# Re-timing of the per-head attention stages across the projection steps, and of the copy of the queries out of PSUM, on the scalar, vector and tensor engines

A Trainium2 kernel in raw Bass, reviewed for correctness before it was run.

## The reference

~~~python
import math
import jax
import jax.numpy as jnp
from jax import lax
import numpy as np
D_MODEL = 2048
BATCH = 1
SEQ = 256
DEPTH = 2
N_A = DEPTH // 2
N_B = DEPTH - N_A
EXPAND = 2
D_INNER = EXPAND * D_MODEL
SSM_HEAD_DIM = 64
N_SSM_HEADS = D_INNER // SSM_HEAD_DIM
D_STATE = 128
N_GROUPS = 8
HEADS_PER_GROUP = N_SSM_HEADS // N_GROUPS
CONV_W = 4
CONV_DIM = D_INNER + 2 * N_GROUPS * D_STATE
IN_DIM = D_INNER + CONV_DIM + N_SSM_HEADS
CHUNK = 128
DIFF_HEAD_DIM = 64
N_DIFF_HEADS = D_MODEL // (2 * DIFF_HEAD_DIM)
Q_BLOCK = 128
NUM_BUCKETS = 32
MAX_DISTANCE = 128
D_FF = 4 * D_MODEL
NORM_EPS = 1e-6
kernel_name = "yoco_mamba2_diffattn_block"
def rms_norm(x, w, eps=NORM_EPS):
    xf = x.astype(jnp.float32)
    y = xf * lax.rsqrt(jnp.mean(xf * xf, axis=-1, keepdims=True) + eps)
    return (y * w.astype(jnp.float32)).astype(x.dtype)
def sq_relu_mlp(u, w1, w2):
    return jnp.square(jax.nn.relu(u @ w1)) @ w2
def causal_depthwise_conv(x, w, b):
    out = lax.conv_general_dilated(
        x, w[:, None, :], window_strides=(1,), padding=[(CONV_W - 1, 0)],
        dimension_numbers=("NWC", "WIO", "NWC"), feature_group_count=x.shape[-1])
    return out + b
def ssd_chunked_scan(xs, dt, A, Bm, Cm):
    bsz, L = xs.shape[0], xs.shape[1]
    nc = L // CHUNK
    def to_chunks(t):
        return jnp.moveaxis(t.reshape((bsz, nc, CHUNK) + t.shape[2:]), 1, 0)
    causal = jnp.tril(jnp.ones((CHUNK, CHUNK), dtype=bool))[None, :, :, None, None]
    def step(state, inp):
        x, d, b, c = inp
        a = d * A
        cum = jnp.cumsum(a, axis=1)
        seg = cum[:, :, None] - cum[:, None, :]
        decay = jnp.where(causal, jnp.exp(jnp.where(causal, seg, 0.0)), 0.0)
        cb = jnp.einsum("bign,bjgn->bijg", c, b)
        y_intra = jnp.einsum("bijg,bijgr,bjgr,bjgrp->bigrp", cb, decay, d, x)
        y_inter = jnp.einsum("bign,bgrpn,bigr->bigrp", c, state, jnp.exp(cum))
        to_end = jnp.exp(cum[:, -1:] - cum) * d
        new_state = (state * jnp.exp(cum[:, -1])[..., None, None]
                     + jnp.einsum("bjgn,bjgr,bjgrp->bgrpn", b, to_end, x))
        return new_state, y_intra + y_inter
    state0 = jnp.zeros((bsz, N_GROUPS, HEADS_PER_GROUP, SSM_HEAD_DIM, D_STATE), jnp.float32)
    _, ys = lax.scan(step, state0, (to_chunks(xs), to_chunks(dt), to_chunks(Bm), to_chunks(Cm)))
    return jnp.moveaxis(ys, 0, 1).reshape(xs.shape)
def mamba2_mixer(u, in_proj, conv_w, conv_b, dt_bias, A_log, D_skip, gate_norm_w, out_proj):
    bsz, L, _ = u.shape
    zxbcdt = u @ in_proj
    z = zxbcdt[..., :D_INNER]
    xbc = zxbcdt[..., D_INNER:D_INNER + CONV_DIM]
    dt_raw = zxbcdt[..., D_INNER + CONV_DIM:]
    xbc = jax.nn.silu(causal_depthwise_conv(xbc, conv_w, conv_b))
    xs = xbc[..., :D_INNER].astype(jnp.float32).reshape(bsz, L, N_GROUPS, HEADS_PER_GROUP, SSM_HEAD_DIM)
    Bm = xbc[..., D_INNER:D_INNER + N_GROUPS * D_STATE].astype(jnp.float32).reshape(bsz, L, N_GROUPS, D_STATE)
    Cm = xbc[..., D_INNER + N_GROUPS * D_STATE:].astype(jnp.float32).reshape(bsz, L, N_GROUPS, D_STATE)
    dt = jax.nn.softplus(dt_raw.astype(jnp.float32) + dt_bias.astype(jnp.float32))
    dt = dt.reshape(bsz, L, N_GROUPS, HEADS_PER_GROUP)
    A = -jnp.exp(A_log.astype(jnp.float32)).reshape(N_GROUPS, HEADS_PER_GROUP)
    y = ssd_chunked_scan(xs, dt, A, Bm, Cm)
    y = y + D_skip.astype(jnp.float32).reshape(N_GROUPS, HEADS_PER_GROUP)[:, :, None] * xs
    y = y.reshape(bsz, L, D_INNER)
    g = y * jax.nn.silu(z.astype(jnp.float32))
    g = g.reshape(bsz, L, N_GROUPS, D_INNER // N_GROUPS)
    g = g * lax.rsqrt(jnp.mean(g * g, axis=-1, keepdims=True) + 1e-5)
    g = g.reshape(bsz, L, D_INNER) * gate_norm_w.astype(jnp.float32)
    return g.astype(u.dtype) @ out_proj
def t5_causal_bucket(dist):
    n = jnp.maximum(dist, 0)
    max_exact = NUM_BUCKETS // 2
    nf = jnp.maximum(n, 1).astype(jnp.float32)
    large = max_exact + (jnp.log(nf / max_exact) / math.log(MAX_DISTANCE / max_exact)
                         * (NUM_BUCKETS - max_exact)).astype(jnp.int32)
    large = jnp.minimum(large, NUM_BUCKETS - 1)
    return jnp.where(n < max_exact, n, large)
def diff_attention(u, k, v, w_q, lq1, lk1, lq2, lk2, subln_w, out_proj, rel_bias, lambda_init):
    bsz, S, _ = u.shape
    q = (u @ w_q).reshape(bsz, S, N_DIFF_HEADS, 2, DIFF_HEAD_DIM)
    lam = (jnp.exp(jnp.sum(lq1.astype(jnp.float32) * lk1.astype(jnp.float32)))
           - jnp.exp(jnp.sum(lq2.astype(jnp.float32) * lk2.astype(jnp.float32)))
           + lambda_init)
    scale = DIFF_HEAD_DIM ** -0.5
    kpos = jnp.arange(S, dtype=jnp.int32)
    def block(i):
        start = i * Q_BLOCK
        qb = lax.dynamic_slice_in_dim(q, start, Q_BLOCK, axis=1)
        logits = jnp.einsum("bqhcd,bkhcd->bhcqk", qb, k).astype(jnp.float32) * scale
        qpos = start + jnp.arange(Q_BLOCK, dtype=jnp.int32)
        dist = qpos[:, None] - kpos[None, :]
        bias = jnp.transpose(rel_bias[t5_causal_bucket(dist)], (2, 0, 1))
        logits = logits + bias.astype(jnp.float32)[None, :, None]
        logits = jnp.where((dist >= 0)[None, None, None], logits, -jnp.inf)
        p = jax.nn.softmax(logits, axis=-1)
        attn = p[:, :, 0] - lam * p[:, :, 1]
        return jnp.einsum("bhqk,bkhe->bqhe", attn.astype(v.dtype), v)
    o = lax.map(block, jnp.arange(S // Q_BLOCK))
    o = jnp.moveaxis(o, 0, 1).reshape(bsz, S, N_DIFF_HEADS, 2 * DIFF_HEAD_DIM)
    o = rms_norm(o, subln_w, eps=1e-5) * (1.0 - lambda_init)
    return o.reshape(bsz, S, D_MODEL) @ out_proj
def setup_inputs(seed: int = 0) -> dict:
    key = jax.random.key(seed)
    ks = jax.random.split(key, 32)
    f32 = jnp.float32
    def nrm(k, shape, fan_in):
        return jax.random.normal(k, shape, f32) * (fan_in ** -0.5)
    def gain(k, shape):
        return 1.0 + 0.05 * jax.random.normal(k, shape, f32)
    x = jax.random.normal(ks[0], (BATCH, SEQ, D_MODEL), f32)
    a_in_proj = nrm(ks[1], (N_A, D_MODEL, IN_DIM), D_MODEL)
    a_conv_w = nrm(ks[2], (N_A, CONV_W, CONV_DIM), CONV_W)
    a_conv_b = 0.01 * jax.random.normal(ks[3], (N_A, CONV_DIM), f32)
    dt0 = jnp.exp(jax.random.uniform(ks[4], (N_A, N_SSM_HEADS), f32, math.log(1e-3), math.log(1e-1)))
    a_dt_bias = dt0 + jnp.log(-jnp.expm1(-dt0))
    a_A_log = jnp.log(jax.random.uniform(ks[5], (N_A, N_SSM_HEADS), f32, 1.0, 16.0))
    a_D = gain(ks[6], (N_A, N_SSM_HEADS))
    a_gate_norm_w = gain(ks[7], (N_A, D_INNER))
    a_out_proj = nrm(ks[8], (N_A, D_INNER, D_MODEL), D_INNER)
    kv_norm_w = gain(ks[9], (D_MODEL,))
    w_k = nrm(ks[10], (D_MODEL, N_DIFF_HEADS * 2 * DIFF_HEAD_DIM), D_MODEL)
    w_v = nrm(ks[11], (D_MODEL, N_DIFF_HEADS * 2 * DIFF_HEAD_DIM), D_MODEL)
    rel_bias = 0.5 * jax.random.normal(ks[12], (NUM_BUCKETS, N_DIFF_HEADS), f32)
    b_w_q = nrm(ks[13], (N_B, D_MODEL, N_DIFF_HEADS * 2 * DIFF_HEAD_DIM), D_MODEL)
    b_lambda_q1 = 0.1 * jax.random.normal(ks[14], (N_B, DIFF_HEAD_DIM), f32)
    b_lambda_k1 = 0.1 * jax.random.normal(ks[15], (N_B, DIFF_HEAD_DIM), f32)
    b_lambda_q2 = 0.1 * jax.random.normal(ks[16], (N_B, DIFF_HEAD_DIM), f32)
    b_lambda_k2 = 0.1 * jax.random.normal(ks[17], (N_B, DIFF_HEAD_DIM), f32)
    b_subln_w = gain(ks[18], (N_B, 2 * DIFF_HEAD_DIM))
    b_out_proj = nrm(ks[19], (N_B, D_MODEL, D_MODEL), D_MODEL)
    norm_pre_mix = gain(ks[20], (DEPTH, D_MODEL))
    norm_post_mix = gain(ks[21], (DEPTH, D_MODEL))
    norm_pre_mlp = gain(ks[22], (DEPTH, D_MODEL))
    norm_post_mlp = gain(ks[23], (DEPTH, D_MODEL))
    mlp_w1 = nrm(ks[24], (DEPTH, D_MODEL, D_FF), D_MODEL)
    mlp_w2 = nrm(ks[25], (DEPTH, D_FF, D_MODEL), D_FF)
    return {
        "x": x,
        "a_in_proj": a_in_proj, "a_conv_w": a_conv_w, "a_conv_b": a_conv_b,
        "a_dt_bias": a_dt_bias, "a_A_log": a_A_log, "a_D": a_D,
        "a_gate_norm_w": a_gate_norm_w, "a_out_proj": a_out_proj,
        "kv_norm_w": kv_norm_w, "w_k": w_k, "w_v": w_v, "rel_bias": rel_bias,
        "b_w_q": b_w_q, "b_lambda_q1": b_lambda_q1, "b_lambda_k1": b_lambda_k1,
        "b_lambda_q2": b_lambda_q2, "b_lambda_k2": b_lambda_k2,
        "b_subln_w": b_subln_w, "b_out_proj": b_out_proj,
        "norm_pre_mix": norm_pre_mix, "norm_post_mix": norm_post_mix,
        "norm_pre_mlp": norm_pre_mlp, "norm_post_mlp": norm_post_mlp,
        "mlp_w1": mlp_w1, "mlp_w2": mlp_w2,
    }
def reference(x, a_in_proj, a_conv_w, a_conv_b, a_dt_bias, a_A_log, a_D, a_gate_norm_w, a_out_proj,
              kv_norm_w, w_k, w_v, rel_bias,
              b_w_q, b_lambda_q1, b_lambda_k1, b_lambda_q2, b_lambda_k2, b_subln_w, b_out_proj,
              norm_pre_mix, norm_post_mix, norm_pre_mlp, norm_post_mlp, mlp_w1, mlp_w2):
    bsz, S, _ = x.shape
    h = x
    k_shared = None
    v_shared = None
    for l in range(DEPTH):
        u = rms_norm(h, norm_pre_mix[l])
        if l < N_A:
            mix = mamba2_mixer(u, a_in_proj[l], a_conv_w[l], a_conv_b[l], a_dt_bias[l], a_A_log[l],
                               a_D[l], a_gate_norm_w[l], a_out_proj[l])
        else:
            if l == N_A:
                kv_in = rms_norm(h, kv_norm_w)
                k_shared = (kv_in @ w_k).reshape(bsz, S, N_DIFF_HEADS, 2, DIFF_HEAD_DIM)
                v_shared = (kv_in @ w_v).reshape(bsz, S, N_DIFF_HEADS, 2 * DIFF_HEAD_DIM)
            j = l - N_A
            lambda_init = 0.8 - 0.6 * math.exp(-0.3 * l)
            mix = diff_attention(u, k_shared, v_shared, b_w_q[j], b_lambda_q1[j], b_lambda_k1[j],
                                 b_lambda_q2[j], b_lambda_k2[j], b_subln_w[j], b_out_proj[j],
                                 rel_bias, lambda_init)
        h = h + rms_norm(mix, norm_post_mix[l])
        m = sq_relu_mlp(rms_norm(h, norm_pre_mlp[l]), mlp_w1[l], mlp_w2[l])
        h = h + rms_norm(m, norm_post_mlp[l])
    return h
_drawn_inputs = setup_inputs
def setup_inputs(seed=0):
    import zlib
    import numpy as np
    out = dict(_drawn_inputs(seed))
    spreads = {}
    factors = {'a_conv_b': 4.878, 'b_lambda_q1': 200.0, 'b_lambda_q2': 4.089}
    for name, (base, spread) in spreads.items():
        noise = np.random.default_rng([zlib.crc32(name.encode()), seed]).standard_normal(out[name].shape)
        drawn = base * np.exp(spread * noise) if base else spread * noise
        out[name] = jnp.asarray(drawn.astype(out[name].dtype))
    for name, factor in factors.items():
        out[name] = (out[name] * factor).astype(out[name].dtype)
    return out
~~~

## The kernel before

This version gave wrong values:

~~~text
output 0 (1, 256, 2048): relative error 1.032e-01 (under 2e-2 is asked for); farthest at (0, 21, 1388): 1.7749766111373901 for 0.23370015621185303
~~~

Parts that the change does not touch are left out, as marked.

~~~python
from contextlib import ExitStack
import numpy as np
import concourse.bass as bass
from concourse import mybir
F32 = mybir.dt.float32
F32R = mybir.dt.float32r
I32 = mybir.dt.int32
BF16 = mybir.dt.bfloat16
ALU = mybir.AluOpType
ACT = mybir.ActivationFunctionType
AX = mybir.AxisListType.X
P = 128
D = 2048
S = 256
MT = S // P
DI = 2 * D
G = 8
R = 8
PD = 64
NS = 128
NH = G * R
TAPS = 4
# ... lines 23 to 26 left out
HEADS = 16
HG = 4
QG = HEADS // HG
DH = 64
FF = 4 * D
BLK = 512
KT = D // P
NT = D // BLK
PIECES = 4
BUCKETS = 32
MAX_DISTANCE = 128
LAMBDA_INIT = 0.8 - 0.6 * float(np.exp(-0.3))
MASKED = -1.0e30
LEAD = 4
SLAB = 1024
SMALL_LOADS = 10
RING = 4
# ... lines 44 to 68 left out
        assert per % LEAD == 0 and per % RING == 0
        n = self.first + k
        slab = Slab(n, n + t * per)
        slab.arrived += t * (16 * per // RING)
        return slab
    def features(self, b):
        return self.ready0 + self.per_block * (b + 1)
def above(value, floor=0):
    return not isinstance(value, int) or value > floor
class Tally:
    def __init__(self, engine, sem):
        self.engine, self.sem, self.base, self.k, self.at = engine, sem, 0, 0, 0
    def mark(self, ins):
        ins.then_inc(self.sem, 1)
        self.k += 1
    def wait(self, back=0):
        self.engine.wait_ge(self.sem, self.at + self.k - back)
    def enter(self, t, per):
        self.base, self.k = self.base + self.k, 0
        self.at = self.base + t * per
    def leave(self, trips, per):
        assert self.k == per, f"{self.k} marks in the loop body, not {per}"
        self.base, self.k = self.base + per * trips, 0
        self.at = self.base
def column_bcast(ap, n):
    return ap.unsqueeze(2).to_broadcast([ap.shape[0], ap.shape[1], n])
def piece(n):
    return slice(n * D // PIECES, (n + 1) * D // PIECES)
def build(nc, w, out):
    mix = Phase(1 + 20 + 7 * 28 + 8, G, None)
    mlp0 = Phase(8 + 7 * 32 + 24, FF // BLK, mix)
    att = Phase(24 + 3 * 32 + 8, QG, mlp0, per_block=HG)
    mlp1 = Phase(8 + 7 * 32 + 24, FF // BLK, att)
    in_proj, out_proj = w["a_in_proj"][0], w["a_out_proj"][0]
    w_q, w_k, w_v, o_proj = w["b_w_q"][0], w["w_k"], w["w_v"], w["b_out_proj"][0]
    def units(*names):
        return [(n, i) for n, c in names for i in range(c)]
    MIX_FIRST = units(("xs", 8), ("bc", 4), ("z", 8))
    MIX_BODY = units(("xs", 8), ("bc", 4), ("acc", 8), ("z", 8))
    ACC = units(("acc", 8))
    MLP_FIRST = units(("up", 8))
    MLP_BODY = units(("up1", 8), ("acc0", 8), ("up0", 8), ("acc1", 8))
    MLP_LAST = units(("up1", 8), ("acc0", 8), ("acc1", 8))
    ATT_FIRST = units(("q", 8), ("k", 8), ("v", 8))
    ATT_BODY = units(("q", 8), ("k", 8), ("v", 8), ("acc", 8))
    SPREAD = {True: ("z", 3), False: ("acc", 7)}
    STATE = {True: ("z", 6), False: ("z", 3)}
    SILU_BC = {True: ("z", 0), False: ("acc", 0)}
    LAST_AT = (0, 2, 4, 6)
    HEAD_AT = (0, 3, 5, 8)
    DECAY = {True: ("z", 4), False: ("acc", 3)}
    INTRA = {True: ("z", 4), False: ("acc", 7)}
    ctx = ExitStack()
    with ctx:
        def sb(name, shape, dt=F32, stack=ctx):
            return stack.enter_context(nc.sbuf_tensor(name, shape, dt))
        def sem(name):
            return ctx.enter_context(nc.semaphore(name))
        h = sb("h", [P, MT, D])
        y = sb("y", [P, MT, D])
        raw = sb("raw", [P, RING, SLAB])
        whi = sb("whi", [P, LEAD, SLAB], F32R)
        wlo = sb("wlo", [P, LEAD, SLAB], F32R)
        xhi = sb("xhi", [P, KT, S], F32R)
        xlo = sb("xlo", [P, KT, S], F32R)
        bhi = [sb("bhi0", [P, 4, S], F32R)]
        blo = [sb("blo0", [P, 4, S], F32R)]
        postw = sb("postw", [P, D])
        junk = sb("junk", [P, MT, D], BF16)
        ident = sb("ident", [P, P])
        par = sb("par", [P, 4 * P])
        subw = sb("subw", [P, 1])
        diag = sb("diag", [P, MT, P])
        part = sb("part", [P, MT, NT + PIECES])
        ssy, ssh = part[:, :, 0:NT], part[:, :, NT:]
        stat = sb("stat", [P, 24])
        sum_y, sum_h, rsy, rsh, ssg, rsg, ssa, rsa, rs_x, rs_h, rs_a = (stat[:, 2 * i:2 * i + 2] for i in range(11))
        neglam = sb("neglam", [P, 4])
        relrow = sb("relrow", [HEADS, BUCKETS])
        bias_row = sb("bias_row", [HEADS, S + P])
        lamv = sb("lamv", [P, 4, DH])
        ps = ctx.enter_context(nc.psum_tensor("ps", [P, 8, BLK], F32))
        mem = ExitStack()
        def mb(name, shape, dt=F32):
            return sb(name, shape, dt, mem)
        par_rows = mb("par_rows", [P, 4, P])
        pre = mb("pre", [P, 6, TAPS - 1 + S])
        conv = mb("conv", [P, 6, S])
        xs = mb("xs", [P, MT, BLK])
        xd = mb("xd", [P, MT, BLK])
        xe = mb("xe", [P, BLK])
        yg = mb("yg", [P, MT, BLK])
        zs = mb("zs", [P, MT, BLK])
        cumb = mb("cumb", [P, R, S])
        m = mb("m", [P, MT, R, P])
        cbm = mb("cbm", [P, MT, P])
        bt = mb("bt", [P, NS])
        state = mb("state", [NS, BLK])
# ... lines 167 to 201 left out
        cum_dram = nc.dram_tensor("cum_scratch", [NH, S], F32, kind="Internal").ap()
        bias_dram = nc.dram_tensor("bias_scratch", [HEADS, P, S + P], F32, kind="Internal").ap()
# ... lines 204 to 308 left out
        def _(pool):
# ... lines 310 to 352 left out
            def group(g):
# ... lines 354 to 360 left out
                g_.tensor_copy(gcum[:, :, :], cum[:, :, bass.ds(g * R, R)]).then_inc(cpar_ready, 1)
                if not above(g):
                    pool.wait_ge(cumt_ready, 1)
                    pool.dma_start(cum_dram, cumt[:, :]).then_inc(cum_out, 16)
# ... lines 365 to 416 left out
        def _(act):
# ... lines 418 to 482 left out
            def mix_step(first, g, unit, i):
                if (unit, i) == ("xs", 1) and not first:
                    act.wait_ge(gated, g)
                    for c in range(MT):
                        square_sum(c, yg[:, c, :], ssg[:, c:c + 1], g_sq)
                if (unit, i) == ("xs", 7):
                    if not first:
                        act.wait_ge(silu_done, 2 * g)
                    for b in range(2):
# ... lines 492 to 526 left out
            def steps(ph, first_k, order, body, t=0, per=0, urgent=False):
                for k, (unit, i) in enumerate(order):
                    ahead = ph.slab(first_k + k + LEAD, t, per)
                    if urgent and k == len(order) - 1:
                        body(unit, i)
                        if ahead:
                            split(ahead)
                        continue
                    if ahead:
                        split(ahead)
                        act.wait_ge(hi_ready, ahead.used)
                    else:
                        act.wait_ge(slab_used, ph.slab(first_k + k).used)
                    body(unit, i)
            steps(mix, 1, MIX_FIRST, lambda u, i: mix_step(True, 0, u, i))
            with act.Fori(0, G - 1) as t:
                steps(mix, 21, MIX_BODY, lambda u, i: mix_step(False, t + 1, u, i), t, 28)
            act.wait_ge(gated, G)
            for c in range(MT):
                square_sum(c, yg[:, c, :], ssg[:, c:c + 1], g_sq)
            act.wait_ge(gt_done, G)
            block_hi()
            steps(mix, 217, ACC, lambda u, i: output_norm(mix, i), urgent=True)
            def mlp(ph):
                def up(which, b):
                    if above(b):
                        act.wait_ge(h_ready, ph.features(b - 1))
                    for n in range(2):
                        chain.mark(sc.activation(relu[:, n, :], ps[:, n, :], ACT.Relu))
                    chain.wait()
                    for n in range(2):
                        last = sc.activation(bhi[which][:, 2 * n:2 * n + 2, :].rearrange("p f s -> p (f s)"),
                                             relu[:, n, :], ACT.Square)
                    last.then_inc(b_hi, 1)
                def step(unit, i, b):
                    if i == 7 and unit[:2] == "up":
                        up(int(unit[2:] or 0), b + {"up": 0, "up1": 1, "up0": 2}[unit])
                steps(ph, 0, MLP_FIRST, lambda u, i: step(u, i, 0))
                with act.Fori(0, 7) as t:
                    chain.enter(t, 4)
                    steps(ph, 8, MLP_BODY, lambda u, i: step(u, i, 2 * t), t, 32)
                chain.leave(7, 4)
                steps(ph, 232, MLP_LAST, lambda u, i: output_norm(ph, i) if u == "acc1" else step(u, i, 14), urgent=True)
            square_sums(1)
            normed(1, (32,), (xhi,))
            mlp(mlp0)
            square_sums(2)
            normed(2, (16, 64), (xhi, khi))
            def attend(j, p, start=HEAD_AT):
                for i in range(HG):
                    n = HG * p + i
                    if j == start[i] + 1:
                        act.wait_ge(lg_ready, n + 1)
                        for c in range(2):
                            sc.activation(lg[i % 2][:, c, 0:S], lg[i % 2][:, c, 0:S], ACT.Exp,
                                          bias=nmax[i % 2][:, c:c + 1], accum_out=psum_[i % 2][:, c:c + 1])
                            last = sc.activation(lg[i % 2][:, c, S:], lg[i % 2][:, c, S:], ACT.Exp,
                                                 bias=nmax[i % 2][:, 2 + c:3 + c], accum_out=psum_[i % 2][:, 2 + c:3 + c])
                        last.then_inc(ex_ready, 1)
                    if j == start[i] + 4:
                        act.wait_ge(at_t, n + 1)
                        sc.activation(att_t[:, :], ps[:, 5, 0:S + P], ACT.Copy).then_inc(at_copied, 1)
                    if j == start[i] + 6:
                        act.wait_ge(o_done, n + 1)
                        for c in range(MT):
                            square_sum(c, ps[:, 6, c * P:(c + 1) * P], ssa[:, c:c + 1], o_sq)
                    if j == start[i] + 8:
                        act.wait_ge(ot_done, n + 1)
                        sc.activation(bhi[0][:, i, :], ps[:, i % 2, 0:S], ACT.Copy, scale=subw[:, :]).then_inc(b_hi, 1)
            def att_step(first, g, unit, i):
                if unit in "qk" and not first:
                    attend(i + 8 * (unit == "k"), g - 1)
                if (unit, i) == ("v", 0) and not first:
                    attend(16, g - 1)
                if i == 7 and unit == "q":
                    sc.activation(qt[:, :, :].rearrange("p f s -> p (f s)"), ps[:, 0:2, :].rearrange("p b n -> p (b n)"),
                                  ACT.Copy).then_inc(q_copied, 1)
                if i == 7 and unit == "k":
                    sc.activation(kt_[:, :, :].rearrange("p f s -> p (f s)"), ps[:, 3:5, :].rearrange("p b n -> p (b n)"),
                                  ACT.Copy).then_inc(k_copied, 1)
                if i == 7 and unit == "v":
                    sc.activation(v[:, :, :], ps[:, 5:7, :], ACT.Copy).then_inc(v_copied, 1)
            steps(att, 0, ATT_FIRST, lambda u, i: att_step(True, 0, u, i))
            with act.Fori(0, QG - 1) as t:
                steps(att, 24, ATT_BODY, lambda u, i: att_step(False, t + 1, u, i), t, 32)
            for j in range(15):
                attend(j, QG - 1, LAST_AT)
            steps(att, 120, ACC, lambda u, i: output_norm(att, i), urgent=True)
            square_sums(3)
            normed(3, (48,), (xhi,))
            mlp(mlp1)
        @block.vector
        def _(dve):
            chain = Tally(dve, dve_chain)
            ve = nc.vector
            def split(s):
                dve.wait_ge(hi_ready, s.n + 1)
                ve.tensor_tensor(out=wlo[:, s.split, :], in0=raw[:, s.raw, :], in1=whi[:, s.split, :].bitcast(F32),
                                 op=ALU.subtract).then_inc(lo_ready, 1)
            def link(ins):
                chain.mark(ins)
                chain.wait()
            def inverse_rms(dst, src, n, eps):
                chain.mark(ve.tensor_scalar(rs_x, src, 1.0 / n, eps, ALU.mult, ALU.add))
                chain.mark(ve.tensor_scalar(rs_h, src, -0.5 / n, -0.5 * eps, ALU.mult, ALU.add))
                chain.wait(back=1)
                link(ve.tensor_scalar(rs_a.bitcast(I32), rs_x.bitcast(I32), 1, None, ALU.logical_shift_right))
                link(ve.tensor_scalar(dst.bitcast(I32), rs_a.bitcast(I32), -1.0, float(0x5F3759DF), ALU.mult, ALU.add))
                for step in range(3):
                    for c in (slice(0, 1), slice(1, 2)):
                        if step > 0:
                            chain.wait(back=1)
                        chain.mark(ve.scalar_tensor_tensor(out=rs_a[:, c], in0=dst[:, c], scalar=rs_h[:, c], in1=dst[:, c],
                                                           op0=ALU.mult, op1=ALU.mult))
                    for c in (slice(0, 1), slice(1, 2)):
                        chain.wait(back=1)
                        chain.mark(ve.scalar_tensor_tensor(out=dst[:, c], in0=rs_a[:, c], scalar=1.5, in1=dst[:, c],
                                                           op0=ALU.add, op1=ALU.mult))
                chain.wait()
            def diagonal(rs, done):
                for t in range(MT):
                    ve.tensor_scalar(diag[:, t, :], ident[:, :], rs[:, t:t + 1], None, ALU.mult).then_inc(done, 1)
            def steps(ph, first_k, order, body, t=0, per=0, urgent=False):
# ... lines 650 to 743 left out
            def mix_step(first, g, unit, i):
                if first and (unit, i) == ("xs", 4):
                    mix_cum()
                if (unit, i) == ("xs", 2) and not first:
                    dve.wait_ge(g_sq, 2 * g)
                    inverse_rms(rsg, ssg, BLK, 1e-5)
                    diagonal(rsg, g_ready)
                if (unit, i) == ("xs", 4) or (first and (unit, i) == ("z", 1)):
# ... lines 752 to 754 left out
                    dve.wait_ge(cpar_ready, g + 1)
                    if not first:
                        dve.wait_ge(y_done, g)
                    for c in range(MT):
# ... lines 759 to 762 left out
                if (unit, i) in (("xs", 7), ("bc", 3)):
# ... lines 764 to 768 left out
                    dve.wait_ge(pre_ready, 3 * g + (2 if unit == "xs" else 3))
                    if not first:
                        dve.wait_ge(spread_done, 2 * g)
                        dve.wait_ge(y_done, g)
                    for f in range(lo, hi):
                        chain.mark(ve.tensor_scalar(conv[:, f, :], pre[:, f, 0:S], cpar[:, 0, f:f + 1], None, ALU.mult))
                    for tap in range(1, TAPS):
                        for f in range(lo, hi):
# ... lines 777 to 782 left out
                            else:
                                chain.mark(ins)
                    if (unit, i) == ("xs", 7) and not first:
                        dve.wait_ge(b_hi, g)
                        block_lo()
# ... lines 788 to 805 left out
                    by_head = lambda ap: ap.rearrange("p (r d) -> p r d", r=R)
                    chain.mark(ve.tensor_tensor(out=by_head(xd[:, 1, :]), in0=by_head(ps[:, 2, :]),
                                                in1=column_bcast(ecum[:, bass.ds(g * R, R)], PD), op=ALU.mult))
                    chain.mark(ve.tensor_tensor(out=yg[:, :, :], in0=yg[:, :, :], in1=ps[:, 5:7, :], op=ALU.add))
                    chain.wait()
                    link(ve.tensor_tensor(out=yg[:, 1, :], in0=yg[:, 1, :], in1=xd[:, 1, :], op=ALU.add))
                    dve.wait_ge(zs_ready, g + 1)
                    ve.tensor_tensor(out=yg[:, :, :], in0=yg[:, :, :], in1=zs[:, :, :], op=ALU.mult).then_inc(gated, 1)
            dve.wait_ge(y_zeroed, 1)
            steps(mix, 1, MIX_FIRST, lambda u, i: mix_step(True, 0, u, i))
            with dve.Fori(0, G - 1) as t:
                chain.enter(t, 41)
                steps(mix, 21, MIX_BODY, lambda u, i: mix_step(False, t + 1, u, i), t, 28)
            chain.leave(G - 1, 41)
            dve.wait_ge(g_sq, 2 * G)
            inverse_rms(rsg, ssg, BLK, 1e-5)
            diagonal(rsg, g_ready)
            dve.wait_ge(b_hi, G)
            block_lo()
            steps(mix, 217, ACC, lambda u, i: add_output(mix, G - 1, i), urgent=True)
            residual(0)
            normed(1, (32,), (xhi,), (xlo,))
            def mlp(ph, r):
                def up(which, b):
                    dve.wait_ge(b_hi, ph.features(b))
                    for n in range(2):
                        chain.mark(ve.tensor_tensor(out=sq[:, n, :], in0=relu[:, n, :], in1=relu[:, n, :], op=ALU.mult))
                    for n in range(2):
                        chain.wait(back=1 - n)
                        last = ve.tensor_tensor(
                            out=blo[which][:, 2 * n:2 * n + 2, :].rearrange("p f s -> p (f s)"), in0=sq[:, n, :],
                            in1=bhi[which][:, 2 * n:2 * n + 2, :].rearrange("p f s -> p (f s)").bitcast(F32), op=ALU.subtract)
                    last.then_inc(h_ready, 1)
                def step(unit, i, b):
                    if unit[:2] == "up" and i == 7:
                        up(int(unit[2:] or 0), b + {"up": 0, "up1": 1, "up0": 2}[unit])
                    if unit[:3] == "acc":
                        add_output(ph, b + int(unit[3:]), i)
                dve.wait_ge(y_zeroed, r + 1)
                steps(ph, 0, MLP_FIRST, lambda u, i: step(u, i, 0))
                with dve.Fori(0, 7) as t:
                    chain.enter(t, 4)
                    steps(ph, 8, MLP_BODY, lambda u, i: step(u, i, 2 * t), t, 32)
                chain.leave(7, 4)
                steps(ph, 232, MLP_LAST, lambda u, i: step(u, i, 14), urgent=True)
            mlp(mlp0, 1)
            residual(1)
            normed(2, (16, 64), (xhi, khi), (xlo, klo))
            def attend(j, p, start=HEAD_AT):
                for i in range(HG):
                    n = HG * p + i
                    if j == start[i]:
                        dve.wait_ge(lg_done, n + 1)
                        dve.wait_ge(tab_in, 16 * (p + 1))
                        l = lg[i % 2]
                        for cols, bias in ((slice(0, S), tab[:, i, :]), (slice(S, S + P), tab[:, i, P:])):
                            for c in range(2):
                                last = ve.scalar_tensor_tensor(out=l[:, c, cols], in0=ps[:, 2 + 5 * c, cols], scalar=DH ** -0.5,
                                                               in1=bias, op0=ALU.mult, op1=ALU.add)
                            chain.mark(last)
                        chain.wait(back=1)
                        ve.tensor_reduce(nmax[i % 2][:, 0:2], l[:, :, 0:S], AX, ALU.max, negate=True)
                        chain.wait()
                        ve.tensor_reduce(nmax[i % 2][:, 2:4], l[:, :, S:], AX, ALU.max, negate=True).then_inc(lg_ready, 1)
                    if j == start[i] + 2:
                        dve.wait_ge(ex_ready, n + 1)
                        if i >= 2:
                            dve.wait_ge(at_t, n - 1)
                        l, a = lg[i % 2], at[i % 2]
                        link(ve.reciprocal(rinv[:, :], psum_[i % 2][:, :]))
                        link(ve.tensor_tensor(out=rinv[:, 1:4:2], in0=rinv[:, 1:4:2],
                                              in1=neglam[:, 0:1].to_broadcast([P, 2]), op=ALU.mult))
                        for q, cols in enumerate((slice(0, S), slice(S, S + P))):
                            chain.mark(ve.tensor_scalar(l[:, 1, cols], l[:, 1, cols], rinv[:, 2 * q + 1:2 * q + 2], None,
                                                        ALU.mult))
                        for q, cols in enumerate((slice(0, S), slice(S, S + P))):
                            chain.wait(back=1 - q)
                            last = ve.scalar_tensor_tensor(out=a[:, cols], in0=l[:, 0, cols], scalar=rinv[:, 2 * q:2 * q + 1],
                                                           in1=l[:, 1, cols], op0=ALU.mult, op1=ALU.add)
                        last.then_inc(at_ready, 1)
                    if j == start[i] + 6:
                        dve.wait_ge(o_sq, 2 * n + 2)
                        ve.tensor_copy(ob[:, :, :], ps[:, 6, 0:S].rearrange("p (c e) -> p c e", c=MT)).then_inc(o_ready, 1)
                        inverse_rms(rsa, ssa, P, 1e-5)
                        diagonal(rsa, o_ready)
                    if j == start[i] + 8:
                        dve.wait_ge(b_hi, att.ready0 + n + 1)
                        ve.scalar_tensor_tensor(out=blo[0][:, i, :], in0=ps[:, i % 2, 0:S], scalar=subw[:, :],
                                                in1=bhi[0][:, i, :].bitcast(F32), op0=ALU.mult, op1=ALU.subtract)\
                            .then_inc(h_ready, 1)
            def att_step(first, g, unit, i):
                if unit in "qk" and not first:
                    attend(i + 8 * (unit == "k"), g - 1)
                if (unit, i) == ("v", 0) and not first:
                    attend(16, g - 1)
                if unit == "acc":
                    add_output(att, g - 1, i)
            dve.wait_ge(y_zeroed, 3)
            dve.wait_ge(subw_ready, 1)
            steps(att, 0, ATT_FIRST, lambda u, i: att_step(True, 0, u, i))
            with dve.Fori(0, QG - 1) as t:
                chain.enter(t, 88)
                steps(att, 24, ATT_BODY, lambda u, i: att_step(False, t + 1, u, i), t, 32)
            chain.leave(QG - 1, 88)
            for j in range(15):
                attend(j, QG - 1, LAST_AT)
            steps(att, 120, ACC, lambda u, i: add_output(att, QG - 1, i), urgent=True)
            residual(2)
            normed(3, (48,), (xhi,), (xlo,))
            mlp(mlp1, 3)
            residual(3)
        @block.tensor
        def _(pe):
            te = nc.tensor
            def three(outs, lhs, rhs, start, stop):
                (lh, ll), (rh, rl) = lhs, rhs
                te.matmul(outs, lh, rh, start=start, stop=False, skip_group_check=True)
                te.matmul(outs, lh, rl, start=False, stop=False, skip_group_check=True)
                return te.matmul(outs, ll, rh, start=False, stop=stop, skip_group_check=True)
            def slot(s, tiles):
                return [t[:, s.split, :].rearrange("p (t n) -> p t n", t=tiles) for t in (whi, wlo)]
            def feature_major(s, i, bank, x, tiles=2, cols=BLK, half=0, last_i=7):
                pe.wait_ge(lo_ready, s.n + 1)
                wh, wl = slot(s, tiles)
                for f in range(cols // P):
                    for j in range(tiles):
                        k = i * tiles + j
                        dst = ps[:, bank + f // 2, (f % 2 + half) * S:(f % 2 + half + 1) * S]
                        c = slice(f * P, (f + 1) * P)
                        last = three(dst, (wh[:, j, c], wl[:, j, c]), (x[0][:, k, :], x[1][:, k, :]),
                                     start=(k == 0 and f % 2 + half == 0), stop=(i == last_i and j == tiles - 1))
                last.then_inc(slab_used, 1)
            def token_major(s, i, slabs, bank, x, tiles=2, cols=BLK):
                pe.wait_ge(lo_ready, s.n + 1)
                wh, wl = slot(s, tiles)
                for t in range(MT):
                    for j in range(tiles):
                        k = i * tiles + j
                        c = slice(t * P, (t + 1) * P)
                        if cols == BLK:
                            dst, start = ps[:, bank + t, :], k == 0
                        else:
                            dst, start = ps[:, bank, t * cols:(t + 1) * cols], k == 0 and t == 0
# ... lines 949 to 990 left out
            def mix_step(first, g, unit, i, s):
                if unit == "xs":
                    feature_major(s, i, 0, x)
                if unit == "bc":
                    if i == 0 and not first:
                        pe.wait_ge(gated, g)
                    feature_major(s, i % 2, 2, x, tiles=8, cols=P, half=i // 2, last_i=1)
                if unit == "z":
                    if i == 0 and not first:
                        pe.wait_ge(acc_added, 4 * g - 1)
                    token_major(s, i, 8, 3, x)
                if unit == "acc":
                    output(mix, s, i, g - 1)
                if (unit, i) == ("xs", 7) and not first:
                    transpose_block(g)
                if first and (unit, i) == ("xs", 3):
# ... lines 1007 to 1013 left out
                if (unit, i) == ("z", 7):
                    if not first:
                        pe.wait_ge(acc_added, 4 * g)
                    for c in range(MT):
# ... lines 1018 to 1024 left out
                pe.wait_ge(da_ready, 1)
                for c in range(MT):
                    te.matmul(ps[:, 7, c * NH:(c + 1) * NH], causal[:, :], da[:, c, :], start=True, stop=True,
                              skip_group_check=True)
                te.matmul(ps[:, 7, 2 * NH:3 * NH], ones[:, :], da[:, 0, :], start=True, stop=True,
                          skip_group_check=True).then_inc(cum_done, 1)
            def transpose_block(g):
                pe.wait_ge(g_ready, 2 * g)
                for c in range(MT):
                    for f in range(4):
                        last = te.matmul(ps[:, 5 + f // 2, (f % 2) * S + c * P:(f % 2) * S + (c + 1) * P],
                                         yg[:, c, f * P:(f + 1) * P], diag[:, c, :], start=True, stop=True,
                                         skip_group_check=True)
                last.then_inc(gt_done, 1)
            for k, (unit, i) in enumerate(MIX_FIRST):
                mix_step(True, 0, unit, i, mix.slab(1 + k))
                if (unit, i) == ("xs", 6):
                    pe.wait_ge(cum_ready, 1)
                    for c in range(MT):
                        last = te.transpose(ps[0:NH, 7, c * P:(c + 1) * P], cum[:, c, :], ident[:, :])
                    last.then_inc(cumt_done, 1)
            with pe.Fori(0, G - 1) as t:
                for k, (unit, i) in enumerate(MIX_BODY):
                    mix_step(False, t + 1, unit, i, mix.slab(21 + k, t, 28))
            transpose_block(G)
            for k, (unit, i) in enumerate(ACC):
                output(mix, mix.slab(217 + k), i, G - 1)
            transpose_x(1)
            def mlp(ph, r):
                def up(s, i, b):
                    if i == 0 and above(b):
                        pe.wait_ge(b_hi, ph.features(b - 1))
                    feature_major(s, i, 0, x)
                def step(unit, i, b, s):
                    if unit[:2] == "up":
                        up(s, i, b + {"up": 0, "up1": 1, "up0": 2}[unit])
                    else:
                        output(ph, s, i, b + int(unit[3:]), int(unit[3:]))
                for k, (unit, i) in enumerate(MLP_FIRST):
                    pe.wait_ge(x_lo, 8 * r + max(2, i + 1))
                    step(unit, i, 0, ph.slab(k))
                with pe.Fori(0, 7) as t:
                    for k, (unit, i) in enumerate(MLP_BODY):
                        step(unit, i, 2 * t, ph.slab(8 + k, t, 32))
                for k, (unit, i) in enumerate(MLP_LAST):
                    step(unit, i, 14, ph.slab(232 + k))
            mlp(mlp0, 1)
            transpose_x(2)
            def attend(j, p, q_done, start=HEAD_AT):
                for i in range(HG):
                    n = HG * p + i
                    if j == start[i]:
                        if i > 0:
                            pe.wait_ge(lg_ready, n)
                        for c in range(2):
                            cs = slice(c * DH, (c + 1) * DH)
                            te.matmul(ps[:, 2 + 5 * c, 0:S], qt[cs, i, P:], kt_[cs, i, :], start=True, stop=True,
                                      skip_group_check=True)
                            last = te.matmul(ps[:, 2 + 5 * c, S:S + P], qt[cs, i, 0:P], kt_[cs, i, 0:P], start=True,
                                             stop=True, skip_group_check=True)
                        last.then_inc(lg_done, 1)
                    if j == start[i] + 6:
                        pe.wait_ge(at_copied, n + 1)
                        if above(n):
                            pe.wait_ge(o_ready, 3 * n)
                        te.matmul(ps[:, 6, P:2 * P], att_t[:, 0:P], v[:, 0, i * P:(i + 1) * P], start=True, stop=False,
                                  skip_group_check=True)
                        te.matmul(ps[:, 6, P:2 * P], att_t[:, P:2 * P], v[:, 1, i * P:(i + 1) * P], start=False, stop=True,
                                  skip_group_check=True)
                        te.matmul(ps[:, 6, 0:P], att_t[:, 2 * P:], v[:, 0, i * P:(i + 1) * P], start=True, stop=True,
                                  skip_group_check=True).then_inc(o_done, 1)
                    if j == start[i] + 8:
                        pe.wait_ge(o_ready, 3 * (n + 1))
                        pe.wait_ge(q_copied, q_done)
                        if i >= 2:
                            pe.wait_ge(h_ready, att.ready0 + n - 1)
                        for c in range(MT):
                            last = te.matmul(ps[:, i % 2, c * P:(c + 1) * P], ob[:, c, :], diag[:, c, :],
                                             start=True, stop=True, skip_group_check=True)
                        last.then_inc(ot_done, 1)
                    if j == start[i] + 4:
                        pe.wait_ge(at_ready, n + 1)
                        if i > 0:
                            pe.wait_ge(at_copied, n)
                        for b in range(3):
                            last = te.transpose(ps[:, 5, b * P:(b + 1) * P], at[i % 2][:, b * P:(b + 1) * P], ident[:, :])
                        last.then_inc(at_t, 1)
            def att_step(first, g, unit, i, s):
                if unit == "q":
                    feature_major(s, i, 0, x)
                if unit == "k":
                    feature_major(s, i, 3, xk)
                if unit == "v":
                    if i == 0 and not first:
                        pe.wait_ge(o_ready, 3 * HG * g)
                    token_major(s, i, 8, 5, xk)
                if unit == "acc":
                    if i == 0:
                        pe.wait_ge(k_copied, g + 1)
                    if i == 2:
                        pe.wait_ge(v_copied, g + 1)
                    output(att, s, i, g - 1)
                if unit in "qk" and not first:
                    if (unit, i) == ("q", 0):
                        pe.wait_ge(v_copied, g)
                    if (unit, i) == ("q", 3):
                        pe.wait_ge(acc_added, NT * (att.block0 + g - 1))
                    attend(i + 8 * (unit == "k"), g - 1, g + 1)
                if (unit, i) == ("v", 0) and not first:
                    attend(16, g - 1, g + 1)
            for k, (unit, i) in enumerate(ATT_FIRST):
                if k < 8:
                    pe.wait_ge(x_lo, 16 + max(2, i + 1))
                att_step(True, 0, unit, i, att.slab(k))
            with pe.Fori(0, QG - 1) as t:
                for k, (unit, i) in enumerate(ATT_BODY):
                    att_step(False, t + 1, unit, i, att.slab(24 + k, t, 32))
            pe.wait_ge(v_copied, QG)
            for j in range(15):
                attend(j, QG - 1, QG, LAST_AT)
            for k, (unit, i) in enumerate(ACC):
                output(att, att.slab(120 + k), i, QG - 1)
            transpose_x(3)
            mlp(mlp1, 3)
INPUTS = ["x", "a_in_proj", "a_conv_w", "a_conv_b", "a_dt_bias", "a_A_log", "a_D", "a_gate_norm_w", "a_out_proj",
          "kv_norm_w", "w_k", "w_v", "rel_bias", "b_w_q", "b_lambda_q1", "b_lambda_k1", "b_lambda_q2", "b_lambda_k2",
          "b_subln_w", "b_out_proj", "norm_pre_mix", "norm_post_mix", "norm_pre_mlp", "norm_post_mlp",
          "mlp_w1", "mlp_w2"]
def kernel(**inputs):
    import concourse.bacc as bacc
    from concourse.bass_utils import run_bass_kernel_spmd
    nc = bacc.Bacc("TRN2", target_bir_lowering=False, num_devices=1)
    arrays, aps = {}, {}
    for name in INPUTS:
        arrays[name] = np.ascontiguousarray(inputs[name])
        aps[name] = nc.dram_tensor(name, arrays[name].shape, mybir.dt.from_np(arrays[name].dtype),
                                   kind="ExternalInput").ap()
    out = nc.dram_tensor("out", (1, S, D), F32, kind="ExternalOutput").ap()
    build(nc, aps, out)
    return run_bass_kernel_spmd(nc, [arrays], core_ids=[0]).results[0]["out"]
~~~

## The change

The attention work of head group g-1 is interleaved with the q and k projections of group g. The change gives each head two explicit step numbers, one for its logits (later stages follow at fixed offsets) and one for the transposed, normalised output. The fourth head's logits are issued during the last q step, and `qt` is refilled for the next group one step later, at the first k step. All sixteen stages then fit in the sixteen q and k steps, so the extra call at the first v step goes away.

~~~diff
--- before.py
+++ after.py
@@ -113,10 +113,10 @@
     ATT_BODY = units(("q", 8), ("k", 8), ("v", 8), ("acc", 8))
     SPREAD = {True: ("z", 3), False: ("acc", 7)}
     STATE = {True: ("z", 6), False: ("z", 3)}
     SILU_BC = {True: ("z", 0), False: ("acc", 0)}
-    LAST_AT = (0, 2, 4, 6)
-    HEAD_AT = (0, 3, 5, 8)
+    HEADS_AT = ((0, 3, 5, 7), (9, 11, 13, 15))
+    LAST_AT = ((0, 2, 4, 6), (8, 10, 12, 14))
     DECAY = {True: ("z", 4), False: ("acc", 3)}
     INTRA = {True: ("z", 4), False: ("acc", 7)}
     ctx = ExitStack()
     with ctx:
@@ -571,35 +571,33 @@
             normed(1, (32,), (xhi,))
             mlp(mlp0)
             square_sums(2)
             normed(2, (16, 64), (xhi, khi))
-            def attend(j, p, start=HEAD_AT):
+            def attend(j, p, at_steps=HEADS_AT):
                 for i in range(HG):
                     n = HG * p + i
-                    if j == start[i] + 1:
+                    if j == at_steps[0][i] + 1:
                         act.wait_ge(lg_ready, n + 1)
                         for c in range(2):
                             sc.activation(lg[i % 2][:, c, 0:S], lg[i % 2][:, c, 0:S], ACT.Exp,
                                           bias=nmax[i % 2][:, c:c + 1], accum_out=psum_[i % 2][:, c:c + 1])
                             last = sc.activation(lg[i % 2][:, c, S:], lg[i % 2][:, c, S:], ACT.Exp,
                                                  bias=nmax[i % 2][:, 2 + c:3 + c], accum_out=psum_[i % 2][:, 2 + c:3 + c])
                         last.then_inc(ex_ready, 1)
-                    if j == start[i] + 4:
+                    if j == at_steps[0][i] + 4:
                         act.wait_ge(at_t, n + 1)
                         sc.activation(att_t[:, :], ps[:, 5, 0:S + P], ACT.Copy).then_inc(at_copied, 1)
-                    if j == start[i] + 6:
+                    if j == at_steps[0][i] + 6:
                         act.wait_ge(o_done, n + 1)
                         for c in range(MT):
                             square_sum(c, ps[:, 6, c * P:(c + 1) * P], ssa[:, c:c + 1], o_sq)
-                    if j == start[i] + 8:
+                    if j == at_steps[1][i]:
                         act.wait_ge(ot_done, n + 1)
                         sc.activation(bhi[0][:, i, :], ps[:, i % 2, 0:S], ACT.Copy, scale=subw[:, :]).then_inc(b_hi, 1)
             def att_step(first, g, unit, i):
                 if unit in "qk" and not first:
                     attend(i + 8 * (unit == "k"), g - 1)
-                if (unit, i) == ("v", 0) and not first:
-                    attend(16, g - 1)
-                if i == 7 and unit == "q":
+                if i == 0 and unit == "k":
                     sc.activation(qt[:, :, :].rearrange("p f s -> p (f s)"), ps[:, 0:2, :].rearrange("p b n -> p (b n)"),
                                   ACT.Copy).then_inc(q_copied, 1)
                 if i == 7 and unit == "k":
                     sc.activation(kt_[:, :, :].rearrange("p f s -> p (f s)"), ps[:, 3:5, :].rearrange("p b n -> p (b n)"),
@@ -850,12 +848,12 @@
                 steps(ph, 232, MLP_LAST, lambda u, i: step(u, i, 14), urgent=True)
             mlp(mlp0, 1)
             residual(1)
             normed(2, (16, 64), (xhi, khi), (xlo, klo))
-            def attend(j, p, start=HEAD_AT):
+            def attend(j, p, at_steps=HEADS_AT):
                 for i in range(HG):
                     n = HG * p + i
-                    if j == start[i]:
+                    if j == at_steps[0][i]:
                         dve.wait_ge(lg_done, n + 1)
                         dve.wait_ge(tab_in, 16 * (p + 1))
                         l = lg[i % 2]
                         for cols, bias in ((slice(0, S), tab[:, i, :]), (slice(S, S + P), tab[:, i, P:])):
@@ -866,9 +864,9 @@
                         chain.wait(back=1)
                         ve.tensor_reduce(nmax[i % 2][:, 0:2], l[:, :, 0:S], AX, ALU.max, negate=True)
                         chain.wait()
                         ve.tensor_reduce(nmax[i % 2][:, 2:4], l[:, :, S:], AX, ALU.max, negate=True).then_inc(lg_ready, 1)
-                    if j == start[i] + 2:
+                    if j == at_steps[0][i] + 2:
                         dve.wait_ge(ex_ready, n + 1)
                         if i >= 2:
                             dve.wait_ge(at_t, n - 1)
                         l, a = lg[i % 2], at[i % 2]
@@ -882,23 +880,21 @@
                             chain.wait(back=1 - q)
                             last = ve.scalar_tensor_tensor(out=a[:, cols], in0=l[:, 0, cols], scalar=rinv[:, 2 * q:2 * q + 1],
                                                            in1=l[:, 1, cols], op0=ALU.mult, op1=ALU.add)
                         last.then_inc(at_ready, 1)
-                    if j == start[i] + 6:
+                    if j == at_steps[0][i] + 6:
                         dve.wait_ge(o_sq, 2 * n + 2)
                         ve.tensor_copy(ob[:, :, :], ps[:, 6, 0:S].rearrange("p (c e) -> p c e", c=MT)).then_inc(o_ready, 1)
                         inverse_rms(rsa, ssa, P, 1e-5)
                         diagonal(rsa, o_ready)
-                    if j == start[i] + 8:
+                    if j == at_steps[1][i]:
                         dve.wait_ge(b_hi, att.ready0 + n + 1)
                         ve.scalar_tensor_tensor(out=blo[0][:, i, :], in0=ps[:, i % 2, 0:S], scalar=subw[:, :],
                                                 in1=bhi[0][:, i, :].bitcast(F32), op0=ALU.mult, op1=ALU.subtract)\
                             .then_inc(h_ready, 1)
             def att_step(first, g, unit, i):
                 if unit in "qk" and not first:
                     attend(i + 8 * (unit == "k"), g - 1)
-                if (unit, i) == ("v", 0) and not first:
-                    attend(16, g - 1)
                 if unit == "acc":
                     add_output(att, g - 1, i)
             dve.wait_ge(y_zeroed, 3)
             dve.wait_ge(subw_ready, 1)
@@ -1069,12 +1065,12 @@
                 for k, (unit, i) in enumerate(MLP_LAST):
                     step(unit, i, 14, ph.slab(232 + k))
             mlp(mlp0, 1)
             transpose_x(2)
-            def attend(j, p, q_done, start=HEAD_AT):
+            def attend(j, p, q_done, at_steps=HEADS_AT):
                 for i in range(HG):
                     n = HG * p + i
-                    if j == start[i]:
+                    if j == at_steps[0][i]:
                         if i > 0:
                             pe.wait_ge(lg_ready, n)
                         for c in range(2):
                             cs = slice(c * DH, (c + 1) * DH)
@@ -1082,9 +1078,9 @@
                                       skip_group_check=True)
                             last = te.matmul(ps[:, 2 + 5 * c, S:S + P], qt[cs, i, 0:P], kt_[cs, i, 0:P], start=True,
                                              stop=True, skip_group_check=True)
                         last.then_inc(lg_done, 1)
-                    if j == start[i] + 6:
+                    if j == at_steps[0][i] + 6:
                         pe.wait_ge(at_copied, n + 1)
                         if above(n):
                             pe.wait_ge(o_ready, 3 * n)
                         te.matmul(ps[:, 6, P:2 * P], att_t[:, 0:P], v[:, 0, i * P:(i + 1) * P], start=True, stop=False,
@@ -1092,18 +1088,18 @@
                         te.matmul(ps[:, 6, P:2 * P], att_t[:, P:2 * P], v[:, 1, i * P:(i + 1) * P], start=False, stop=True,
                                   skip_group_check=True)
                         te.matmul(ps[:, 6, 0:P], att_t[:, 2 * P:], v[:, 0, i * P:(i + 1) * P], start=True, stop=True,
                                   skip_group_check=True).then_inc(o_done, 1)
-                    if j == start[i] + 8:
+                    if j == at_steps[1][i]:
                         pe.wait_ge(o_ready, 3 * (n + 1))
                         pe.wait_ge(q_copied, q_done)
                         if i >= 2:
                             pe.wait_ge(h_ready, att.ready0 + n - 1)
                         for c in range(MT):
                             last = te.matmul(ps[:, i % 2, c * P:(c + 1) * P], ob[:, c, :], diag[:, c, :],
                                              start=True, stop=True, skip_group_check=True)
                         last.then_inc(ot_done, 1)
-                    if j == start[i] + 4:
+                    if j == at_steps[0][i] + 4:
                         pe.wait_ge(at_ready, n + 1)
                         if i > 0:
                             pe.wait_ge(at_copied, n)
                         for b in range(3):
@@ -1129,10 +1125,8 @@
                         pe.wait_ge(v_copied, g)
                     if (unit, i) == ("q", 3):
                         pe.wait_ge(acc_added, NT * (att.block0 + g - 1))
                     attend(i + 8 * (unit == "k"), g - 1, g + 1)
-                if (unit, i) == ("v", 0) and not first:
-                    attend(16, g - 1, g + 1)
             for k, (unit, i) in enumerate(ATT_FIRST):
                 if k < 8:
                     pe.wait_ge(x_lo, 16 + max(2, i + 1))
                 att_step(True, 0, unit, i, att.slab(k))
~~~

## The check

The check is the build for the chip, then a run in the instruction-level simulator with its race detector on. The run must end, and the outputs must be finite and agree with the reference within bounds. The ways it can end:

A. it passes
B. a data race: two accesses to the same memory (SBUF, PSUM or DRAM) that nothing orders, a PSUM bank conflict among them
C. a semaphore race: a wait that different increments can meet, or an increment or clear that is not ordered with a wait and can change what the wait sees
D. deadlock or hang: instructions wait on each other for ever, whether the build finds the cycle, the simulator stops, or the run times out
E. NaN or inf turns up in an output or on the way
F. wrong values: finite, but they differ from the reference by more than the check allows
G. a read of memory that was never written or still holds another tile's data, or an access out of bounds
H. the build refuses the kernel: no space, an operand or instruction that the hardware rules do not allow, or a check of the builder such as low-precision accumulation
I. the chip stops the program with an error

## The review, before the run

**What the old version got wrong.** With `HEAD_AT = (0, 3, 5, 8)`, head 3's logits ran at j=8. In that step head 0's output transpose came first and did `pe.wait_ge(q_copied, q_done)`. So the logits were ordered after ACT had refilled `qt` at (q,7) with the next group's queries. That is a deterministic wrong operand for three of the sixteen heads, which fits finite wrong values with no race.

**`qt` (the place that deserves the least trust).**
- PE now reads it last at j=7, and ACT rewrites it at (k,0).
- ACT calls `attend(8, g-1)` first. There head 3 matches `j == at_steps[0][i] + 1` and does `act.wait_ge(lg_ready, n + 1)`.
- DVE increments `lg_ready` only after `dve.wait_ge(lg_done, n + 1)`, which PE raises on the logits matmul. The read is therefore closed before the overwrite.
- The new contents are read at j=0 of the next trip, after `pe.wait_ge(v_copied, g)`. ACT issues that copy later than the q copy.
- The last group waits for `v_copied` at QG.

**PSUM banks 0 and 1.**
- Q accumulates there until (q,7). ACT reads them at (k,0), one slab later than before, so the slab waits are only stronger.
- The first output transpose is at j=9 and waits for `q_copied >= g+1`. The count after (k,0) of group g is exactly g+1, and it ends at QG.
- K goes to banks 3 and 4, and logits to 2 and 7, so nothing writes 0 or 1 between (q,7) and j=9.
- Heads 2 and 3 reuse the banks behind `h_ready >= ready0+n-1`, which means the head two earlier is finished.

**Stage table in the loop.**
- Logits at 0,3,5,7; exp at 1,4,6,8; combine at 2,5,7,9.
- Transposes at 4,7,9,11; product with v at 6,9,11,13; output transposes at 9,11,13,15.
- Every stage lies in 0..15, so dropping `attend(16, ...)` on all three engines loses nothing.
- `LAST_AT` gives the same steps as before, ending at 14 inside `range(15)`.

**Deadlock.**
- At j=9 PE does head 0's transpose, head 1's product and head 2's transposes. At j=11 it does the same for heads 1, 2 and 3. ACT follows in the same order.
- DVE waits on ACT in the same step (`o_sq`, `b_hi`). ACT needs only DVE work from earlier steps: `o_ready` from 6,9,11,13 for transposes at 9,11,13,15, and `at_ready` two steps back.
- The `q_copied` wait at j=9 needs ACT at (k,0), which needs DVE at j=7 and PE at j=7. No cycle.

**`ob` and `diag` (single copies).** DVE refills them at 9, 11 and 13 after `o_sq`. That depends on `o_done` of a matmul PE issues after the previous head's output transpose in the same step. The order over i secures this.

**`att_t` (single copy).** Head 2's copy at j=9 waits for `at_t`, raised after head 1's product in PE order. Head 3 at j=11 is the same.

**`lg`, `nmax`, `psum_`, `at` (two copies each).** Head 3 takes `lg[1]` at DVE j=7, after head 1's combine at j=5. `at[1]` is rewritten at j=9 behind `at_t >= n-1`.

**Banks 5 and 6.** V's first step still waits for `o_ready >= 3*HG*g`, now met by DVE j=13. Bank 5 is guarded by `at_copied`, `v_copied` and the `acc_added` wait at (q,3).

**`kt_` and `v`.** They are refilled at (k,7) and (v,7). Their last reads are at j=7 and j=13.

**Chain count.** Each head makes 2+2+2 marks plus 16 in `inverse_rms`, so 22. Four heads make 88, matching `chain.enter(t, 88)` and the assertion.

**`bhi[0]` and `blo[0]`.** They are written after `ot_done`, later in PE order than the previous `acc` reads.

**Numerics, shapes and legality.** No operand, shape or dtype changes. Group 0's q copy also happens at (k,0), since the test does not depend on `first`.

What remains is a second value error hidden under the first, or a use of the removed name `HEAD_AT` in code not shown.

A 0.89, B 0.03, C 0.01, D 0.02, E 0.005, F 0.03, G 0.005, H 0.005, I 0.005

Forecast: A

## The result

The version passed the check.

## Why

**The fault that went away.** In the version before, step 8 held two things on PE. The loop over `i` reached head 0's output transpose first, with `pe.wait_ge(q_copied, q_done)`, and head 3's logits afterwards. `q_done` is g+1, so the logits ran only after ACT had refilled `qt` with group g's queries. Three in-loop trips give three wrong heads: 3, 7 and 11. The last group used `LAST_AT` and was spared. Everything was ordered, but in the wrong order, so the result was wrong values (1.032e-01) and not a race.

**`qt` now.** PE reads it last at step 7. ACT refills it in `if i == 0 and unit == "k":`, after `attend(8, g-1)` in the same body. There head 3 meets `at_steps[0][i] + 1` = 8 and executes `act.wait_ge(lg_ready, n + 1)`. DVE raises that count only behind `dve.wait_ge(lg_done, n + 1)`, which PE raises on the logits matmul. The chain PE, DVE, ACT closes the read before the write.

**Slips near this one (none was run).**
- Logits at 7 with the copy still at (q,7): in `attend(7)` ACT waits only for head 1's `at_t`. PE issues those transposes before head 3's logits in the loop over `i`. Nothing would order the copy after the logits, which is a race on `qt`.
- Copy at (k,0) with head 0's output still at step 8: on PE, `pe.wait_ge(q_copied, q_done)` stands before the matmuls that raise `ot_done`. On ACT, `act.wait_ge(ot_done, n + 1)` stands in `attend(8)`, before the copy that raises `q_copied`. PE would wait for ACT and ACT for PE, for ever. With the logits at 0, 3, 5 and 7, this is why the outputs need their own tuple, starting at 9, in place of a fixed offset of 8.
- Copy at (k,0) with head 3's logits still at 8 and its exp at 9: ACT would pass the copy with no wait on that head's logits.

**Banks 0 and 1.** The output transposes write them from step 9, behind `q_copied` at g+1. The copy that drains the banks happens once per group, so that count is exact. Heads 2 and 3 reuse the two banks behind `pe.wait_ge(h_ready, att.ready0 + n - 1)`.

**Single buffers.** At steps 9, 11 and 13 PE issues head i's output transpose and then head i+1's product. DVE refills `ob` and `diag` only after `o_sq`, which follows `o_done` of that product. `att_t` holds in the same way: at 9 and 11 the earlier head's product stands before the later head's transposes.

**Completeness.** The in-loop stages end at step 15, so removing `attend(16, ...)` drops none. Had the last output stayed at 16, head 3's `b_hi` and `h_ready` increments would be missing. DVE still makes 22 marks per head: 2 for logits, 4 for the combine, 16 in `inverse_rms`. Four heads give the 88 of `chain.enter(t, 88)`.

**Not settled.** The two runs differ in several edits at once, so no run isolates one of them. Part of the slab waiting and `output` are in lines left out above. That they hold rests on the pass.

## On a chip

No chip run is shown. The pass covers values and ordering in the simulator; the Trainium skill's page "PSUM — Partial Sum Buffer" says that two engines on one bank and quadrant at once raise an error and corrupt data on the chip, so the re-timed uses of banks 0, 1, 2, 5, 6 and 7 rest on the same semaphore waits there. Nothing shown says whether the new step numbers make the kernel faster or slower.

## The review in hindsight

The forecast was right. The deciding step was the chain for `qt`: ACT "calls `attend(8, g-1)` first", and head 3's `lg_ready` wait there sits ahead of the copy, while DVE raises `lg_ready` only after `lg_done`. The account of the old failure, an operand replaced in a fixed order by the `q_copied` wait, fits the printed wrong values and the absence of a reported race.

One gap is real. The deadlock part shows that a wait at step 9 closes no cycle, but does not say why 8 would close one: ACT would stand at `ot_done` in `attend(8)` while the copy PE waits for comes later in the same body. That is a margin of one step in the new schedule, and it shows that, with the logits at 0, 3, 5 and 7, the separate output tuple is needed for head 0. The remark that "the slab waits are only stronger" leans partly on lines left out above; the `lg_ready` chain carries the case without it for the groups in the loop, while group 0's copy has no `attend` before it and rests on the slab wait.

## What to carry to other kernels

When a stage of a software pipeline moves, list for each single-copy buffer the step of its last read and the step of its refill, and find the wait that joins them. Steps that share a number still have an order inside the body, and a wait for a refill placed ahead of the last old read can give wrong values without any race. When a copy moves to a later step, check that its engine does not first wait, in that step or an earlier one, for work that itself waits for the copy.
